# A change to a kernel

A Trainium2 kernel in Tile. Each change is traced through the code before it is run; then its result is given, and at the end why.

## The inputs

From the reference program:

~~~python
D_MODEL = 1024
BATCH = 1
SEQ = 512
DEPTH = 1
GRID_W = 64
CTX_LEN = 256
N_ADA = 6
HG_HEADS = 8
HG_DK = 128
HG_DV = 128
HG_CHUNK = 64
CONV_CH = 1024
CONV_K = 31
ATT_HEADS = 8
ATT_KV_HEADS = 4
ATT_GROUP = ATT_HEADS // ATT_KV_HEADS
HEAD_DIM = 128
ROPE_THETA = 10000.0
Q_BLOCK = 128
PEER_HEADS = 8
PEER_NKEYS = 128
PEER_EXPERTS = PEER_NKEYS * PEER_NKEYS
PEER_DQ = 256
PEER_TOPK = 16
PEER_BLOCK = 128
N_BRANCH = 3
EPS = 1e-6
ALPHA = (2 * DEPTH) ** 0.25
BETA = (8 * DEPTH) ** -0.25
IN_SPLITS = (
    ('hg_q', HG_HEADS * HG_DK),
    ('hg_f_fwd', HG_HEADS * HG_DK),
    ('hg_f_bwd', HG_HEADS * HG_DK),
    ('hg_i', HG_HEADS * HG_DV),
    ('hg_g', HG_HEADS * HG_DV),
    ('conv_glu', 2 * CONV_CH),
    ('att_q', ATT_HEADS * HEAD_DIM),
    ('att_k', ATT_KV_HEADS * HEAD_DIM),
    ('att_v', ATT_KV_HEADS * HEAD_DIM),
    ('merge_gate', N_BRANCH * D_MODEL),
)
IN_WIDTH = sum(w for _, w in IN_SPLITS)
_first_inputs = setup_inputs
~~~

The reference program's inputs, by name, type and shape:

~~~text
x: float32 [1, 512, 1024]
c: float32 [1, 1024]
ctx: float32 [1, 256, 1024]
c_ctx: float32 [1024]
w_ada: float32 [1, 1024, 6144]
b_ada: float32 [1, 6144]
w_in: float32 [1, 1024, 12288]
hg_lb_logits: float32 [1, 2, 1024]
hg_norm_g: float32 [1, 128]
w_hg_o: float32 [1, 1024, 1024]
conv_dw: float32 [1, 31, 1024]
conv_b: float32 [1, 1024]
conv_ln_g: float32 [1, 1024]
conv_ln_b: float32 [1, 1024]
w_conv_o: float32 [1, 1024, 1024]
att_qn_g: float32 [1, 128]
att_kn_g: float32 [1, 128]
w_att_o: float32 [1, 1024, 1024]
w_out: float32 [1, 1024, 1024]
ln1_g: float32 [1, 1024]
ln1_b: float32 [1, 1024]
peer_wq: float32 [1, 1024, 2048]
peer_k1: float32 [1, 128, 128]
peer_k2: float32 [1, 128, 128]
peer_u: float32 [1, 16384, 1024]
peer_v: float32 [1, 16384, 1024]
ln2_g: float32 [1, 1024]
ln2_b: float32 [1, 1024]
~~~

## The kernel

This version passes the check below. Parts that the changes do not touch are left out, as marked.

~~~python
from contextlib import ExitStack
import numpy as np
import concourse.bass as bass
import concourse.tile as tile
from concourse import mybir
from concourse.masks import make_identity
F32 = mybir.dt.float32
F32R = mybir.dt.float32r
I32 = mybir.dt.int32
U32 = mybir.dt.uint32
U8 = mybir.dt.uint8
BF16 = mybir.dt.bfloat16
F16 = mybir.dt.float16
GS = 2.0 ** 15
AF = mybir.ActivationFunctionType
ALU = mybir.AluOpType
AX = mybir.AxisListType
PSUM = bass.MemoryType.PSUM
T, TC, D, KT = 512, 256, 1024, 8
NB, NBC = T // 128, TC // 128
H = 8
NCAND = 50
TOPK = 16
EPS = 1e-6
ALPHA = 2 ** 0.25
TINY = float(np.finfo(np.float32).tiny)
LEVELS = (1, 2, 4, 8, 16, 32, 64)
Z_Q, Z_FF, Z_FB, Z_I, Z_G, Z_CA, Z_CG, Z_AQ, Z_AK, Z_AV, Z_MG = 0, 8, 16, 24, 32, 40, 48, 56, 64, 68, 72
# ... lines 29 to 31 left out
    def cols(w, n):
        w = w.reshape(KT, 128, w.shape[-1] // n, n)
        return np.ascontiguousarray(w.transpose(2, 1, 0, 3))
    def part(v):
        return np.ascontiguousarray(v.reshape(-1, 128).T)
# ... lines 37 to 78 left out
def body(tc, I, O):
    nc = tc.nc
    V, A, P, G = nc.vector, nc.scalar, nc.tensor, nc.gpsimd
    def dbg(name, src):
        if name in O:
            nc.sync.dma_start(O[name], src)
    def ap3(t, off, *dims):
        a = t[:]
        return bass.AP(tensor=a.tensor, offset=a.offset + off, ap=[list(a.ap[0])] + [list(d) for d in dims])
    def rowbc(src, n):
        return bass.AP(tensor=src.tensor, offset=src.offset, ap=[[0, 128], [1, n]])
    es = ExitStack()
    const = es.enter_context(tc.tile_pool(name="const", bufs=1))
    wes = ExitStack()
    wp = es.enter_context(tc.tile_pool(name="w", bufs=8))
    pms_ = ExitStack()
    pmm = pms_.enter_context(tc.tile_pool(name="pmm", bufs=3, space=PSUM))
    ident = const.tile([128, 128], F32, name="ident")
    make_identity(nc, ident)
    ones = const.tile([128, 1], F32, name="ones")
    V.memset(ones, 1.0)
    mhalf = const.tile([128, 8], F32, name="mhalf")
    V.memset(mhalf, -0.5)
    def wload(src, subs=(V, V), raw=None):
        raw = wp.tile([128, KT, 128], F32, name="wraw", bufs=3) if raw is None else raw
        nc.sync.dma_start(raw, src)
        his, los = [], []
        for i in range(2):
            r = raw[:, 4 * i:4 * i + 4, :]
            hi = wp.tile([128, 4, 128], F32R, name="whi")
            A.activation(hi, r, AF.Copy)
            lo = wp.tile([128, 4, 128], F32R, name="wlo")
            subs[i].tensor_sub(lo, r, hi.bitcast(F32))
            his.append(hi)
            los.append(lo)
        return his, los
    def split(hi, lo, src):
        A.activation(hi, src, AF.Copy)
        V.tensor_sub(lo, src, hi.bitcast(F32))
    def mm3(out, l, r, first, last):
        (lh, ll), (rh, rl) = l, r
        P.matmul(out, ll, rh, start=first, stop=False)
        P.matmul(out, lh, rl, start=False, stop=False)
        P.matmul(out, lh, rh, start=False, stop=last)
    def projT(out, w, x):
        for k in range(KT):
            mm3(out, [a[k // 4][:, k % 4, :] for a in w], [a[:, k, :] for a in x], k == 0, k == KT - 1)
    def pspow(out, ps, mul, tmp):
        V.tensor_scalar(tmp, ps, mul, EPS, op0=ALU.mult, op1=ALU.add)
        G.tensor_tensor(out, tmp, mhalf[:, :tmp.shape[-1]], op=ALU.pow)
    mod = const.tile([128, 48, 2], F32, name="mod")
    silc = const.tile([128, KT, 2], F32, name="silc")
    bada = const.tile([128, 48], F32, name="bada")
    cc = const.tile([128, KT, 2], F32, name="cc")
    nc.scalar.dma_start(cc, I['cc'])
    nc.scalar.dma_start(bada, I['b_ada'])
    A.activation(silc, cc, AF.Sigmoid)
    V.tensor_mul(silc, silc, cc)
    silp = const.tile([128, KT, 4], F32R, name="silp")
    V.tensor_copy(silp[:, :, 0:2], silc)
    V.tensor_sub(silp[:, :, 2:4], silc, silp[:, :, 0:2].bitcast(F32))
    comb = const.tile([128, 2], F32, name="comb")
    V.tensor_add(comb[:4, :], ident[:4, 0:2], ident[:4, 2:4])
    def ada_src(t, q_):
        return I['w_ada'][t, :, q_ * 2:q_ * 2 + 2, :].rearrange("p k (a e) -> p (k a) e", e=128)
    def ada(t, pool, row, rbufs, weights):
        ps = pmm.tile([128, 512], F32, name="mm")
        for q_ in range(4):
            his, los = weights(q_)
            for i in range(2):
                k = q_ * 2 + i
                hi, lo = [x[i].rearrange("p k e -> p (k e)") for x in (his, los)]
                P.matmul(ps[:4, :], silp[:, k, :], hi, start=k == 0, stop=False)
                P.matmul(ps[:2, :], silp[:, k, 0:2], lo, start=False, stop=k == KT - 1)
            if q_ < 3:
                yield
        row = pool.tile([128, 512], F32, name=row, bufs=rbufs)
        V.tensor_copy(row[:4, :], ps[:4, :])
        yield
        pt = pmm.tile([128, 4, 2], F32, name="mm")
        for i in range(4):
            P.matmul(pt[:, i, :], row[:4, i * 128:(i + 1) * 128], comb[:4, :], start=True, stop=True)
        V.tensor_tensor(mod[:, 4 * t:4 * t + 4, :], pt, bada[:, 4 * t:4 * t + 4, None].to_broadcast([128, 4, 2]), op=ALU.add)
        yield
    es1 = ExitStack()
    es2 = ExitStack()
    xp = es2.enter_context(tc.tile_pool(name="xp", bufs=1))
    xhl = [xp.tile([128, KT, T], F32R, name=n) for n in ("xh", "xl")]
    cxs = ExitStack()
    cx = cxs.enter_context(tc.tile_pool(name="cx", bufs=1))
    chl = [cx.tile([128, KT, TC], F32R, name=n) for n in ("ch", "cl")]
    css = ExitStack()
    cst = css.enter_context(tc.tile_pool(name="cst", bufs=1))
    masks = cst.tile([128, 7, 128], U8, name="masks")
    hgn = cst.tile([128, 1], F32, name="hgn")
    nc.scalar.dma_start(hgn, I['hg_g'])
    dw = cst.tile([128, KT, 31], F32, name="dw")
    nc.scalar.dma_start(dw, I['dw'])
    chan = {}
    for n in ('cb', 'clg', 'clb'):
        chan[n] = cst.tile([128, KT], F32, name=n)
        nc.scalar.dma_start(chan[n], I[n])
    hcs = ExitStack()
    hc = hcs.enter_context(tc.tile_pool(name="hc", bufs=1))
    og = hc.tile([128, H, T], F32, name="og")
    u = hc.tile([128, KT, T], F32, name="u")
    hs = ExitStack()
    hp = hs.enter_context(tc.tile_pool(name="hp", bufs=2))
    psc = hs.enter_context(tc.tile_pool(name="psc", bufs=2, space=PSUM))
    pms = hs.enter_context(tc.tile_pool(name="pms", bufs=3, space=PSUM))
    for half in range(2):
        ks = range(4 * half, 4 * half + 4)
        for t in (half, 2 + half):
            for _ in ada(t, hp, "sg", 2, lambda q_: wload(ada_src(t, q_), (V, V), hp.tile([128, KT, 128], F32, name=("F", "KS", "QP")[q_ % 3]))):
                pass
        V.tensor_scalar(mod[:, 8 + ks[0]:12 + ks[0], :], mod[:, 8 + ks[0]:12 + ks[0], :], 1.0, None, op0=ALU.add)
        for src, hl, j, n in (('xT', xhl, 0, T), ('cT', chl, 1, TC)):
            for k in ks:
                raw = hp.tile([128, T], F32, name="sg")
                nc.scalar.dma_start(raw[:, :n], I[src][:, k, :])
                xm = hp.tile([128, T], F32, name="KM")
                V.tensor_scalar(xm[:, :n], raw[:, :n], mod[:, 8 + k, j:j + 1], mod[:, k, j:j + 1], op0=ALU.mult, op1=ALU.add)
                split(hl[0][:, k, :], hl[1][:, k, :], xm[:, :n])
    mf = hp.tile([128, 7, 128], F32, name="F")
    nc.scalar.dma_start(mf, I['masks'])
    V.tensor_copy(masks, mf)
    lbl = cst.tile([128, 2, H], F32, name="lbl")
    nc.scalar.dma_start(lbl, I['lbl'])
    lbe = cst.tile([128, 2, H], F32, name="lbe")
    V.tensor_sub(lbe, lbl, lbl)
    A.activation(lbe, lbe, AF.Exp)
    lbp = cst.tile([128, 2, H], F32, name="lbp")
    V.reciprocal(lbp, lbe)
    V.tensor_mul(lbp, lbp, lbe)
    lb = cst.tile([128, 2, H], F32, name="lb")
    V.tensor_sub(lb, lbp, lbp)
    omlb = cst.tile([128, 2, H], F32, name="omlb")
    V.tensor_scalar(omlb, lb, -1.0, 1.0, op0=ALU.mult, op1=ALU.add)
    def gates(ps, h, d, f, k, n):
        s = hp.tile([128, T], F32, name="sg")
        A.activation(s[:, :n], ps, AF.Sigmoid)
        V.tensor_scalar(f, s[:, :n], omlb[:, d, h:h + 1], lb[:, d, h:h + 1], op0=ALU.mult, op1=ALU.add)
        V.tensor_scalar(f, f, TINY, None, op0=ALU.max)
        s = hp.tile([128, T], F32, name="sg")
        A.activation(s[:, :n], ps, AF.Sigmoid, scale=-1.0)
        V.tensor_scalar(k, s[:, :n], omlb[:, d, h:h + 1], None, op0=ALU.mult)
    def head(h, Vx, Vc):
        wq, wf, wb, wg = [wload(I['w_in'][z + h]) for z in (Z_Q, Z_FF, Z_FB, Z_G)]
        F = hp.tile([128, 2, T], F32, name="F")
        KS = hp.tile([128, 2, T], F32, name="KS")
        QP = hp.tile([128, 2, T], F32, name="QP")
        KT_ = hp.tile([128, 6, 128], F32, name="KTt")
        S = hp.tile([128, 2, NB, 128], F32, name="S")
        for d, w in ((0, wf), (1, wb)):
            ps = pmm.tile([128, T], F32, name="mm")
            projT(ps[:, :TC], w, chl)
            fc = hp.tile([128, TC], F32, name="fc")
            kc = hp.tile([128, TC], F32, name="kc")
            gates(ps[:, :TC], h, d, fc, kc, TC)
            sc = hp.tile([128, TC + 1], F32, name="scan")
            if d == 0:
                V.memset(sc[:, TC:TC + 1], 1.0)
                V.tensor_tensor_scan(ap3(sc, TC - 1, [-1, TC]), ap3(fc, TC - 1, [-1, TC]), ap3(fc, TC - 1, [-1, TC]),
                                     initial=1.0, op0=ALU.mult, op1=ALU.bypass)
                V.tensor_mul(kc, kc, sc[:, 1:])
            else:
                V.memset(sc[:, 0:1], 1.0)
                V.tensor_tensor_scan(sc[:, 1:], fc, fc, initial=1.0, op0=ALU.mult, op1=ALU.bypass)
                V.tensor_mul(kc, kc, sc[:, :TC])
            pt = pms.tile([128, NBC, 128], F32, name="ms")
            for b in range(NBC):
                P.transpose(pt[:, b, :], kc[:, b * 128:(b + 1) * 128], ident)
            kt = hp.tile([128, NBC, 128], F32, name="kct")
            A.activation(kt, pt, AF.Copy)
            ps = pms.tile([128, 128], F32, name="ms")
            for b in range(NBC):
                P.matmul(ps, kt[:, b, :], Vc[:, b, :], start=b == 0, stop=b == NBC - 1)
            V.tensor_copy(S[:, d, 0 if d == 0 else NB - 1, :], ps)
        for d, w in ((0, wf), (1, wb)):
            ps = pmm.tile([128, T], F32, name="mm")
            projT(ps, w, xhl)
            gates(ps, h, d, F[:, d, :], KS[:, d, :], T)
        ps = pmm.tile([128, T], F32, name="mm")
        projT(ps, wq, xhl)
        s = hp.tile([128, T], F32, name="sg")
        A.activation(s, ps, AF.Sigmoid)
        q = hp.tile([128, T], F32, name="q", bufs=1)
        V.tensor_mul(q, ps, s)
        for d in range(2):
            V.tensor_mul(QP[:, d, :], q, F[:, d, :])
        scT = hp.tile([128, NB, 128], F32, name="scT")
        KM = hp.tile([128, T], F32, name="KM")
        V.tensor_add(KM, KS[:, 0, :], KS[:, 1, :])
        ps = psc.tile([128, NB, 128], F32, name="sc")
# ... lines 273 to 276 left out
        for li, w_ in enumerate(LEVELS):
            n = T // w_
            KM = hp.tile([128, T], F32, name="KM")
            km4 = KM[:].rearrange("p (b x i) -> p b x i", x=2, i=w_)
            A.activation(km4, ap3(KS, 0, [2 * w_, n // 2], [T + w_, 2], [1, w_]), AF.Copy)
            ps = psc.tile([128, NB, 128], F32, name="sc")
# ... lines 283 to 290 left out
            nt = hp.tile([128, 2, n // 2], F32, name=f"tot{w_}", bufs=1)
            V.tensor_tensor(nt, ap3(tot, 0, [n, 2], [2, n // 2]), ap3(tot, 1, [n, 2], [2, n // 2]), op=ALU.mult)
            tot = nt
        for d in range(2):
            pt = pms.tile([128, 3, 128], F32, name="ms")
# ... lines 296 to 299 left out
        for d in range(2):
            for j in range(3):
                b = j if d == 0 else 3 - j
                nb = b + 1 if d == 0 else b - 1
                ps = pms.tile([128, 128], F32, name="ms")
                P.matmul(ps, KT_[:, 3 * d + b - d, :], Vx[:, b, :], start=True, stop=True)
                V.scalar_tensor_tensor(S[:, d, nb, :], S[:, d, b, :], tot[:, d, b:b + 1], ps, op0=ALU.mult, op1=ALU.add)
        oT = pms.tile([128, NB, 128], F32, name="ms")
# ... lines 308 to 312 left out
    def head_out(h, oT, wg):
        sq = hp.tile([128, T], F32, name="sg")
        A.activation(sq, oT, AF.Square)
        st = pms.tile([128, NB], F32, name="ms")
        for b in range(NB):
            P.matmul(st[:, b:b + 1], sq[:, b * 128:(b + 1) * 128], ones, start=True, stop=True)
        t1 = hp.tile([128, NB], F32, name="st1")
        rs = hp.tile([128, NB], F32, name="st2")
        pspow(rs, st, 1.0 / 128, t1)
        ps = pmm.tile([128, T], F32, name="mm")
        projT(ps, wg, xhl)
        s = hp.tile([128, T], F32, name="sg")
        A.activation(s, ps, AF.Sigmoid)
        V.scalar_tensor_tensor(s, ps, hgn, s, op0=ALU.mult, op1=ALU.mult)
        V.tensor_mul(s, oT, s)
        bc = pms.tile([128, NB, 128], F32, name="ms")
# ... lines 329 to 331 left out
    def conv(j):
        wg, wa = [wload(I['w_in'][z + j]) for z in (Z_CG, Z_CA)]
        ps = pmm.tile([128, T], F32, name="mm")
        projT(ps, wg, xhl)
        s = hp.tile([128, T], F32, name="sg")
        A.activation(s, ps, AF.Sigmoid)
        up = hp.tile([128, T + 30], F32, name="up")
        V.memset(up[:, :15], 0.0)
        V.memset(up[:, T + 15:], 0.0)
        ps = pmm.tile([128, T], F32, name="mm")
        projT(ps, wa, xhl)
        V.tensor_mul(up[:, 15:15 + T], ps, s)
        acc = u[:, j, :]
# ... lines 345 to 347 left out
    for h in range(H):
        w = wload(I['w_in'][Z_I + h])
        Vt = []
        for x, n in ((xhl, NB), (chl, NBC)):
            ps = pmm.tile([128, T], F32, name="mm")
            projT(ps[:, :n * 128], w, x)
            iT = hp.tile([128, T], F32, name="sg")
            A.activation(iT[:, :n * 128], ps[:, :n * 128], AF.Copy)
            pt = pms.tile([128, n, 128], F32, name="ms")
            for b in range(n):
                P.transpose(pt[:, b, :], iT[:, b * 128:(b + 1) * 128], ident)
            v = hp.tile([128, n, 128], F32, name=f"V{n}")
            A.activation(v, pt, AF.Copy)
            Vt.append(v)
        st = head(h, *Vt)
        conv(h)
        head_out(h, *st)
    hs.close()
    dbg('og', og)
    dbg('u', u)
    mx = ExitStack()
    mixp = mx.enter_context(tc.tile_pool(name="mixp", bufs=1, side="right"))
    mix = mixp.tile([128, KT, T], F32, name="mix")
    def merge(i, ohl, wname, pool, tmp="ms"):
        for j in range(KT):
            w = wload(I['w_in'][Z_MG + 8 * i + j])
            ps = pmm.tile([128, T], F32, name="mm")
            projT(ps, w, xhl)
            s = pool.tile([128, T], F32, name=tmp, bufs=2)
            A.activation(s, ps, AF.Sigmoid)
            w = wload(I[wname][j])
            ps = pmm.tile([128, T], F32, name="mm")
            projT(ps, w, ohl)
            if i == 0:
                V.tensor_mul(mix[:, j, :], ps, s)
            else:
                V.tensor_mul(s, ps, s)
                G.tensor_add(mix[:, j, :], mix[:, j, :], s)
    ms = ExitStack()
    mp = ms.enter_context(tc.tile_pool(name="mp", bufs=1))
    pst = ms.enter_context(tc.tile_pool(name="pst", bufs=2, space=PSUM))
    ohl = [mp.tile([128, KT, T], F32R, name=n) for n in ("ohi", "olo")]
    for j in range(KT):
        split(ohl[0][:, j, :], ohl[1][:, j, :], og[:, j, :])
    merge(0, ohl, 'w_hg_o', mp)
    def chan_mean(src, scale):
        st = pst.tile([128, NB], F32, name="st")
        for b in range(NB):
            for j in range(KT):
                P.matmul(st[:, b:b + 1], src[:, j, b * 128:(b + 1) * 128], ones, start=j == 0, stop=j == KT - 1)
        return st
    def bcast(cols):
        bc = pst.tile([128, NB, 128], F32, name="bc")
        for b in range(NB):
            P.matmul(bc[:, b, :], cols[:, b:b + 1].to_broadcast([128, 128]), ident, start=True, stop=True)
        return bc
    st = chan_mean(u, None)
    mu = mp.tile([128, NB], F32, name="mu")
    V.tensor_scalar(mu, st, 1.0 / D, None, op0=ALU.mult)
    bc = bcast(mu)
    sq = mp.tile([128, KT, T], F32, name="sq")
# ... lines 409 to 412 left out
    t1 = mp.tile([128, NB], F32, name="lt")
    rs = mp.tile([128, NB], F32, name="lrs")
    pspow(rs, st, 1.0 / D, t1)
    bc = bcast(rs)
    ohl = [mp.tile([128, KT, T], F32R, name=n) for n in ("ohi", "olo")]
    for j in range(KT):
# ... lines 419 to 421 left out
        s = mp.tile([128, T], F32, name="ms", bufs=2)
        A.activation(s, uj, AF.Sigmoid)
        V.tensor_mul(uj, uj, s)
        split(ohl[0][:, j, :], ohl[1][:, j, :], uj)
    merge(1, ohl, 'w_conv_o', mp)
    ms.close()
    hcs.close()
    css.close()
    pms_.close()
    oats = ExitStack()
    oat = oats.enter_context(tc.tile_pool(name="oat", bufs=1)).tile([128, H, T], F32, name="oat")
    ats = ExitStack()
    pmm = ats.enter_context(tc.tile_pool(name="pmm", bufs=2, space=PSUM))
    ap_ = ats.enter_context(tc.tile_pool(name="ap", bufs=2))
    pss = ats.enter_context(tc.tile_pool(name="pss", bufs=2, space=PSUM))
    ppt = ats.enter_context(tc.tile_pool(name="ppt", bufs=2, space=PSUM))
    cosT = ap_.tile([128, T], F32, name="cosT", bufs=1)
    sinT = ap_.tile([128, T], F32, name="sinT", bufs=1)
    swap = ap_.tile([128, 128], F32, name="swap", bufs=1)
    qng = ap_.tile([128, 2], F32, name="qng", bufs=1)
    for t_, n in ((cosT, 'cosT'), (sinT, 'sinT'), (swap, 'swap')):
        nc.scalar.dma_start(t_, I[n])
    nc.scalar.dma_start(qng[:, 0:1], I['att_qn_g'].rearrange("o d -> d o"))
    nc.scalar.dma_start(qng[:, 1:2], I['att_kn_g'].rearrange("o d -> d o"))
    identr = ap_.tile([128, 128], F32R, name="identr", bufs=1)
    V.tensor_copy(identr, ident)
    SC = 128 ** -0.5
    def square(ps, n):
        sq = ap_.tile([128, T], F32, name="asq", bufs=3)
        A.activation(sq[:, :n * 128], ps[:, :n * 128], AF.Square)
        return sq
    def stat(sq, n):
        st = pmm.tile([128, NB], F32, name="mm")
        for b in range(n):
            P.matmul(st[:, b:b + 1], sq[:, b * 128:(b + 1) * 128], ones, start=True, stop=True)
        t1 = ap_.tile([128, NB], F32, name="at", bufs=2)
        rs = ap_.tile([128, NB], F32, name="ars", bufs=5)
        pspow(rs[:, :n], st[:, :n], 1.0 / 128, t1[:, :n])
        return rs
    def rope(out, zg):
        rot = pmm.tile([128, T], F32, name="mm")
        P.matmul(rot, swap, zg, start=True, stop=True)
        r = ap_.tile([128, T], F32, name="asq", bufs=3)
        V.tensor_mul(r, rot, sinT)
        V.tensor_mul(out, zg, cosT)
        V.tensor_add(out, out, r)
    def bcast1(cols, n):
        bc = pmm.tile([128, NB, 128], F32, name="mm")
        for b in range(n):
            P.matmul(bc[:, b, :], cols[:, b:b + 1].to_broadcast([128, 128]), ident, start=True, stop=True)
        return bc[:].rearrange("p b t -> p (b t)")
    NS = NB + NBC
    ET = mybir.EngineType
    manual = {ET.PE, ET.DVE, ET.Activation, ET.Pool}
    order = ExitStack()
    order.enter_context(tc.manual_schedule(engines=manual))
    todo, ready = [], []
    ADA = {0: [4], 1: [5], 2: [6], 3: [7, 8, 9, 10, 11]}
    def want(z, *more):
        todo.extend([(I['w_in'][z], (G, G)) if isinstance(z, int) else (ada_src(z[0], q_), (G, G)) for z in (z,) + more
                     for q_ in range(1 if isinstance(z, int) else 4)])
    want(Z_AK, Z_AQ, Z_AV, Z_AQ + 1)
    for g in range(3):
        want((ADA[g][0],), Z_AK + g + 1, Z_AQ + 2 * g + 2, Z_AV + g + 1, Z_AQ + 2 * g + 3)
    want(*[(t,) for t in ADA[3]])
    def fetch_next(n=3):
        if todo and len(ready) < n:
            ready.append(wload(*todo.pop(0)))
    def feed():
        fetch_next(1)
        return ready.pop(0)
    kTs, Vas = {}, {}
    qT = [ap_.tile([128, T], F32R, name=n, bufs=1) for n in ("qh", "ql")]
    PT = [ap_.tile([128, NS, T], F32R, name=n, bufs=1) for n in ("PTh", "PTl")]
    SEG = ((xhl, NB, 0), (chl, NBC, NB))
    def key(g):
        kT = kTs[g] = [ap_.tile([128, T + TC], F32R, name=n) for n in ("kh", "kl")]
        w = feed()
        zs = []
        for x, n, o_ in SEG:
            ps = pmm.tile([128, T], F32, name="mm")
            for k in range(KT):
                mm3(ps[:, :n * 128], [a[k // 4][:, k % 4, :] for a in w], [a[:, k, :] for a in x], k == 0, k == KT - 1)
                if k == 3 and n == NB:
                    yield
            zg = ap_.tile([128, T], F32, name="zg", bufs=3)
            A.activation(zg[:, :n * 128], ps[:, :n * 128], AF.Copy, scale=qng[:, 1:2])
            zs.append((zg, square(ps, n)))
            yield
        rss = [stat(sq, n) for (x, n, o_), (zg, sq) in zip(SEG, zs)]
        yield
        for (x, n, o_), (zg, sq), rs in zip(SEG, zs, rss):
            k_ = ap_.tile([128, T], F32, name="qT", bufs=2)[:, :n * 128]
            if n == NB:
                rope(k_, zg)
                V.tensor_mul(k_, k_, bcast1(rs, n))
            else:
                V.tensor_mul(k_, zg[:, :n * 128], bcast1(rs, n)[:, :n * 128])
            sl = slice(o_ * 128, (o_ + n) * 128)
            split(kT[0][:, sl], kT[1][:, sl], k_)
            yield
    def value(g):
        Va = Vas[g] = [ap_.tile([128, NS, 128], F32R, name=n) for n in ("vh", "vl")]
        w = feed()
        vs = []
        for x, n, o_ in SEG:
            ps = pmm.tile([128, T], F32, name="mm")
            for k in range(KT):
                mm3(ps[:, :n * 128], [a[k // 4][:, k % 4, :] for a in w], [a[:, k, :] for a in x], k == 0, k == KT - 1)
                if k == 3 and n == NB:
                    yield
            vT = ap_.tile([128, T], F32, name="zg", bufs=3)
            A.activation(vT[:, :n * 128], ps[:, :n * 128], AF.Copy)
            vs.append(vT)
            yield
        for (x, n, o_), vT in zip(SEG, vs):
            pt = pmm.tile([128, NB, 128], F32, name="mm")
            for b in range(n):
                P.transpose(pt[:, b, :], vT[:, b * 128:(b + 1) * 128], ident)
            split(Va[0][:, o_:o_ + n, :], Va[1][:, o_:o_ + n, :], pt[:, :n, :])
            yield
    qs = {}
    def query(h):
        w = feed()
        ps = pmm.tile([128, T], F32, name="mm")
        for k in range(KT):
            mm3(ps, [a[k // 4][:, k % 4, :] for a in w], [a[:, k, :] for a in xhl], k == 0, k == KT - 1)
            if k % 2 and k < KT - 1:
                yield
        zg = ap_.tile([128, T], F32, name="zg", bufs=3)
        A.activation(zg, ps, AF.Copy, scale=qng[:, 0:1])
        sq = square(ps, NB)
        yield
        rs = stat(sq, NB)
        V.tensor_scalar(rs, rs, SC, None, op0=ALU.mult)
        yield
        qt = ap_.tile([128, T], F32, name="qT", bufs=2)
        rope(qt, zg)
        qs[h] = rs, qt
        yield
    def begin(h):
        split(qT[0], qT[1], qs[h][1])
    pb, sb = {}, {}
    def scores(h, b):
        S = sb[b] = pss.tile([128, T + TC], F32, name="S")
        for sl in (slice(0, T), slice(T, T + TC)):
            mm3(S[:, sl], [t_[:, b * 128:(b + 1) * 128] for t_ in qT], [t_[:, sl] for t_ in kTs[h // 2]], True, True)
    def softmax(h, b):
        rs = qs[h][0]
        S = sb.pop(b)
        m = ap_.tile([128, 1], F32, name="smax")
        V.tensor_reduce(m, S, axis=AX.X, op=ALU.max)
        V.tensor_scalar(m, m, rs[:, b:b + 1], -1.0, op0=ALU.mult, op1=ALU.mult)
        p_ = ap_.tile([128, T + TC], F32, name="P")
        sm = ap_.tile([128, 1], F32, name="ssum")
        A.activation(p_, S, AF.Exp, scale=rs[:, b:b + 1], bias=m, accum_out=sm)
        pb[b] = p_, sm
    def norm(h, b):
        p_, sm = pb[b]
        V.reciprocal(sm, sm)
        V.tensor_scalar(p_, p_, sm, None, op0=ALU.mult)
    def turn(b):
        p_ = pb.pop(b)[0]
        for q_ in range(2):
            pt = ppt.tile([128, 3, 128], F32, name="pt")
            for j in range(3):
                c = q_ * 3 + j
                P.transpose(pt[:, j, :], p_[:, c * 128:(c + 1) * 128], ident)
            o_ = [t_[:, q_ * 3:q_ * 3 + 3, b * 128:(b + 1) * 128] for t_ in PT]
            split(o_[0], o_[1], pt)
    def out(h):
        ps = pmm.tile([128, T], F32, name="mm")
        for s_ in range(NS):
            mm3(ps, [t_[:, s_, :] for t_ in Vas[h // 2]], [t_[:, s_, :] for t_ in PT], s_ == 0, s_ == NS - 1)
        A.activation(oat[:, h, :], ps, AF.Copy)
    def run(*gens):
        for g in gens:
            for _ in g:
                pass
    def go(*gens):
        for g in gens:
            next(g, None)
    def slot(n, early=(), late=(), end=(), pre=()):
        h, b = divmod(n, NB)
        if n + 1 < NB * H:
            softmax(*divmod(n + 1, NB))
        go(*pre)
        if n + 2 < NB * H:
            scores(*divmod(n + 2, NB))
        fetch_next()
        norm(h, b)
        if b == 0 and h:
            out(h - 1)
        go(*early)
        fetch_next()
        turn(b)
        go(*late)
        fetch_next()
        go(*end)
    def do(f, *x):
        f(*x)
        yield
    def adas(g):
        for t in ADA[g]:
            yield from ada(t, ap_, "asq", 3, lambda q_: feed())
    for _ in range(3):
        fetch_next()
    k_, qa, v_, qb = key(0), query(0), value(0), query(1)
    go(k_, k_, k_)
    fetch_next()
    go(qa, k_, qa, k_, qa, k_, qa)
    fetch_next()
    go(v_, qa, v_, qa)
    begin(0)
    go(v_)
    fetch_next()
    scores(0, 0)
    go(v_, qb, v_)
    softmax(0, 0)
    scores(0, 1)
    go(qb)
    for g in range(4):
        n = 8 * g
        a_ = adas(g)
        slot(n, (), (qb, qb))
        slot(n + 1, (qb, a_), (qb, a_), (do(begin, 2 * g + 1),))
        if g == 3:
            for i in range(2, 8):
                if i == 6:
                    order.close()
                slot(n + i, (a_,), (a_, a_), (), (a_,))
            run(a_)
            break
        k_, qa, v_ = key(g + 1), query(2 * g + 2), value(g + 1)
        slot(n + 2, (k_, a_), (k_,), (), (a_, a_))
        slot(n + 3, (k_,), (qa, qa))
        slot(n + 4, (), (qa, k_, qa))
        slot(n + 5, (qa, k_), (k_, qa, v_), (do(begin, 2 * g + 2),))
        qb = query(2 * g + 3)
        slot(n + 6, (v_,), (qb,), (), (v_,))
        slot(n + 7, (qb, v_), (v_,))
    out(H - 1)
    V.tensor_scalar(mod[:, 32:40, :], mod[:, 32:40, :], 1.0, None, op0=ALU.add)
    ats.close()
    pmm = wes.enter_context(tc.tile_pool(name="pmm", bufs=3, space=PSUM))
    m2s = ExitStack()
    m2 = m2s.enter_context(tc.tile_pool(name="m2", bufs=1))
    ohl = [m2.tile([128, KT, T], F32R, name=n) for n in ("ohi", "olo")]
    for j in range(KT):
        split(ohl[0][:, j, :], ohl[1][:, j, :], oat[:, j, :])
    merge(2, ohl, 'w_att_o', m2)
    m2s.close()
    oats.close()
    cxs.close()
    es2.close()
    dbg('mix', mix)
    ths = ExitStack()
    thp = ths.enter_context(tc.tile_pool(name="thp", bufs=1))
    thl = [thp.tile([128, KT, T], F32R, name=n) for n in ("th", "tl")]
    ops = ExitStack()
    op = ops.enter_context(tc.tile_pool(name="op", bufs=2))
    x1 = op.tile([128, NB, D], F32, name="x1", bufs=1)
    ptr = ops.enter_context(tc.tile_pool(name="ptr", bufs=3, space=PSUM))
    ohl = [op.tile([128, KT, T], F32R, name=n, bufs=1) for n in ("ohi", "olo")]
    for j in range(KT):
        split(ohl[0][:, j, :], ohl[1][:, j, :], mix[:, j, :])
    mx.close()
    x1p = es1.enter_context(tc.tile_pool(name="x1p", bufs=1, side="right"))
    thd = [x1p.tile([128, KT, T - 128], F32R, name=n) for n in ("thd", "tld")]
    ttok = x1p.tile([128, D], F32, name="ttok")
    x1d = tc.dram_tile([NB, 128, D], F32, name="x1d")
    lnr = [op.tile([128, D], F32, name=n, bufs=1) for n in ("l1g", "l1b")]
    nc.scalar.dma_start(lnr[0], rowbc(I['ln1_g'], D))
    nc.scalar.dma_start(lnr[1], rowbc(I['ln1_b'], D))
    for j in range(KT):
        w = wload(I['w_out'][j])
        ps = pmm.tile([128, T], F32, name="mm")
        projT(ps, w, ohl)
        xr = op.tile([128, T], F32, name="xr")
        nc.scalar.dma_start(xr, I['xT'][:, j, :])
        A.activation(xr, xr, AF.Copy, scale=ALPHA)
        y = op.tile([128, T], F32, name="y")
        V.scalar_tensor_tensor(y, ps, mod[:, 16 + j, 0:1], xr, op0=ALU.mult, op1=ALU.add)
        pt = ptr.tile([128, NB, 128], F32, name="pt")
        for b in range(NB):
            P.transpose(pt[:, b, :], y[:, b * 128:(b + 1) * 128], ident)
        A.activation(x1[:, :, j * 128:(j + 1) * 128], pt, AF.Copy)
    def layer_norm(xb, g_, b_, pool):
        st = pool.tile([128, 2, 6], F32, name="bst")
        for i in range(2):
            V.bn_stats(st[:, i, :], xb[:, i * 512:(i + 1) * 512])
        mv = pool.tile([128, 2], F32, name="bmv")
        V.bn_aggr(mv, st)
        rs = pool.tile([128, 1], F32, name="brs")
        pspow(rs, mv[:, 1:2], 1.0, mv[:, 1:2])
        V.tensor_scalar(xb, xb, mv[:, 0:1], rs, op0=ALU.subtract, op1=ALU.mult)
        V.tensor_mul(xb, xb, g_)
        V.tensor_add(xb, xb, b_)
    for b in range(NB):
        xb = x1[:, b, :]
        layer_norm(xb, lnr[0], lnr[1], op)
        nc.scalar.dma_start(x1d[b], xb)
        for q_ in range(2):
            pt = ptr.tile([128, NB, 128], F32, name="pt")
            for i in range(4):
                j = q_ * 4 + i
                P.transpose(pt[:, i, :], xb[:, j * 128:(j + 1) * 128], ident)
            tf = op.tile([128, 4, 128], F32, name="tf")
            for i in range(4):
                j = q_ * 4 + i
                V.tensor_scalar(tf[:, i, :], pt[:, i, :], mod[:, 32 + j, 0:1], mod[:, 24 + j, 0:1], op0=ALU.mult, op1=ALU.add)
            sl = (slice(None), slice(q_ * 4, q_ * 4 + 4), slice(b * 128, b * 128 + 128))
            split(thl[0][sl], thl[1][sl], tf)
            if b == 0:
                pt = ptr.tile([128, NB, 128], F32, name="pt")
                for i in range(4):
                    P.transpose(pt[:, i, :], tf[:, i, :], ident)
                A.activation(ttok[:, q_ * 512:(q_ + 1) * 512], pt, AF.Copy)
    dbg('x1', x1)
    dbg('ttok', ttok)
    ops.close()
    NS_ = H * TOPK
    TD = T - 128
    HI = 32
    GT = 8
    NA = 28
    NEG = -3.0e38
    order = ExitStack()
    order.enter_context(tc.manual_schedule(engines=manual))
    gap = es1.enter_context(tc.tile_pool(name="gap", bufs=1, side="right"))
    tks = ExitStack()
    tk = tks.enter_context(tc.tile_pool(name="tk", bufs=2))
    psk = tks.enter_context(tc.tile_pool(name="psk", bufs=4, space=PSUM))
    io8 = gap.tile([128, 128, GT], F16, name="io8")
    arun = gap.tile([128, HI, TD], F32, name="gt")
    exf = tk.tile([128, NB, H, TOPK], F32, name="exf", bufs=1)
    gat = tk.tile([128, NB, H, TOPK], F32, name="gat", bufs=1)
    keys = tk.tile([128, 2, 128], F32, name="keys", bufs=1)
    nc.sync.dma_start(keys, I['k12T'])
    iraw = tk.tile([128, 128], F32, name="iraw", bufs=1)
    nc.sync.dma_start(iraw, I['iota'])
    iotaf = tk.tile([128, NCAND, TOPK], F32, name="eq", bufs=4)
    nc.sync.dma_start(iotaf, I['iotac'].rearrange("p (c k) -> p c k", k=TOPK))
    iotac = tk.tile([128, NCAND, TOPK], BF16, name="iotac", bufs=1)
    vrows = I['v'].rearrange("(a b) d -> a b d", b=128)
    UV = {}
    def fetch(item):
        kind, i = item
        src = {'q': I['wq'], 'u': I['uT'], 'v': None}[kind]
        src = vrows[:, i, :] if kind == 'v' else src[i]
        if kind != 'q':
            src = src.rearrange("p (k e) -> p k e", e=128)
        UV[item] = wload(src, SUBS[kind])
    def activations(pool, name, i2, dst):
        ps = pool.tile([128, TD], F32, name=name)
        projT(ps, UV.pop(('u', i2)), thd)
        A.activation(dst, ps, AF.Gelu_apprx_tanh)
    AHEAD = [1, 3, 5]
    items = []
    for h in range(H):
        items += [('q', 2 * h), ('q', 2 * h + 1)]
        if h in AHEAD:
            items += [('u', AHEAD.index(h))]
    items += [('u', i) for i in range(len(AHEAD), NA)]
    SUBS = {'q': (G, G), 'u': (G, G)}
    pos = [0, 0]
    def ahead(n):
        while pos[0] < min(pos[1] + n, len(items)):
            fetch(items[pos[0]])
            pos[0] += 1
    late = []
    def next_item(pool, name):
        if pos[1] == len(items):
            return
        ahead(3)
# ... lines 797 to 800 left out
        else:
            ps = pool.tile([128, T], F32, name=name)
            projT(ps, UV.pop((kind, i)), thl)
            qT = tk.tile([128, T], F32, name="pq")
            A.activation(qT, ps, AF.Copy)
        while late:
            late.pop()()
        if kind == 'q':
            def scores():
                sc = psk.tile([128, NB, 128], F32, name="sk")
                for b in range(NB):
                    P.matmul(sc[:, b, :], qT[:, b * 128:(b + 1) * 128], keys[:, i % 2, :], start=True, stop=True)
                score[i] = sc
            late.append(scores)
    score = {}
    ahead(2)
# ... lines 817 to 821 left out
    def equal(h, b, cf, pay):
        eb = tk.tile([128, NCAND, TOPK], BF16, name="eb", bufs=4)
        V.tensor_tensor(eb, iotac, cf[:, b:b + 1, :].to_broadcast([128, NCAND, TOPK]), op=ALU.is_equal)
        return h, b, eb, pay
    def pick(h, b, eb, pay):
        eq = tk.tile([128, NCAND, TOPK], F32, name="eq", bufs=4)
        G.tensor_tensor(eq, eb, pay[:, b, :, None].to_broadcast([128, NCAND, TOPK]), op=ALU.mult)
        return h, b, eq
    def total(h, b, eq):
        if b % 2:
            V.tensor_reduce(exf[:, b, h, :], eq[:].rearrange("p c k -> p k c"), axis=AX.X, op=ALU.add)
        else:
            for k in range(TOPK):
                ej = tk.tile([128, NCAND], F32, name="ej")
                A.activation(ej, eq[:, :, k], AF.Copy, accum_out=exf[:, b, h, k:k + 1])
    stage = [[], [], []]
    def decodes():
        new, stage[0] = stage[0][:2], stage[0][2:]
        for x in stage[2]:
            total(*x)
        stage[2] = [pick(*x) for x in stage[1]]
        stage[1] = [equal(*x) for x in new]
    def best(a_, i_, src, wk):
        R = range(NB)
        for b in R:
            V.max(a_[:, b, :8], src[:, b, :])
        for b in R:
            V.max_index(i_[:, b, :8], a_[:, b, :8], src[:, b, :])
        for b in R:
            V.match_replace(out=wk[:, b, :], in_to_replace=a_[:, b, :8], in_values=src[:, b, :], imm_value=NEG)
        for b in R:
            V.max(a_[:, b, 8:], wk[:, b, :])
        for b in R:
            V.max_index(i_[:, b, 8:], a_[:, b, 8:], wk[:, b, :])
    def best_keys(h, s_, vv, ix):
        wk = tk.tile([128, NB, 128], F32, name="wk", bufs=1)
        best(vv[:, s_], ix[:, s_], score.pop(2 * h + s_), wk)
    next_item(pmm, "mm")
    for h in range(H):
        vv = tk.tile([128, 2, NB, TOPK], F32, name="vv")
        ii = tk.tile([128, 2, NB, TOPK], F32, name="ii")
        ix = tk.tile([128, 2, NB, TOPK], U32, name="ix")
        next_item(pmm, "mm")
        best_keys(h, 0, vv, ix)
        decodes()
        for _ in range(2 if h in AHEAD else 1):
            next_item(pmm, "mm")
        best_keys(h, 1, vv, ix)
        decodes()
        V.tensor_copy(ii, ix)
        V.tensor_scalar(ii[:, 0], ii[:, 0], 128.0, None, op0=ALU.mult)
        cand = tk.tile([128, NB, NCAND], F32, name="cand")
        pay = tk.tile([128, NB, NCAND], F32, name="pay")
# ... lines 875 to 883 left out
        ci = tk.tile([128, NB, TOPK], U32, name="ci")
        best(top, ci, cand, cand)
        cf = tk.tile([128, NB, TOPK], BF16, name="cf")
        V.tensor_copy(cf, ci)
        stage[0] += [(h, b, cf, pay) for b in range(NB)]
    TR = [3, 2, 2, 2]
    for n in TR[:2]:
        for _ in range(n):
            next_item(pmm, "mm")
        decodes()
    sm = tk.tile([128, NB, H], F32, name="gsum", bufs=1)
# ... lines 895 to 897 left out
    V.tensor_reduce(sm, gat, axis=AX.X, op=ALU.add)
    V.reciprocal(sm, sm)
    V.tensor_tensor(gat, gat, sm[:, :, :, None].to_broadcast([128, NB, H, TOPK]), op=ALU.mult)
    for n in TR[2:]:
        for _ in range(n):
            next_item(pmm, "mm")
        decodes()
    dbg('exf', exf)
    dbg('gat', gat)
    idx0 = x1p.tile([128, NS_], I32, name="idx0")
    g0 = x1p.tile([128, NS_], F32, name="g0")
    islot = x1p.tile([128, 2, TD], F16, name="islot")
    gslot = x1p.tile([128, 2, TD], F16, name="gslot")
    ei = tk.tile([128, NB - 1, NS_], I32, name="ei", bufs=1)
    V.tensor_copy(ei, exf[:, 1:].rearrange("p b h k -> p b (h k)"))
    e2 = tk.tile([128, 2, NB - 1, NS_], I32, name="e2", bufs=1)
    V.tensor_scalar(e2[:, 0], ei, 7, None, op0=ALU.logical_shift_right)
    V.tensor_scalar(e2[:, 1], ei, 127, None, op0=ALU.bitwise_and)
    ef = tk.tile([128, 2, NB - 1, NS_], F32, name="ef", bufs=1)
    V.tensor_copy(ef, e2)
    for b in range(1, NB):
        pt = psk.tile([128, 3, 128], F32, name="sk")
# ... lines 920 to 924 left out
        gr = tk.tile([128, 128], F32, name="gr")
# ... lines 926 to 929 left out
    V.tensor_copy(g0, gat[:, 0].rearrange("p h k -> p (h k)"))
    tks.close()
    ths.close()
    pes = ExitStack()
    pp = pes.enter_context(tc.tile_pool(name="pp", bufs=2))
    pgs = ExitStack()
    pg = pgs.enter_context(tc.tile_pool(name="pg", bufs=2, space=PSUM))
    ysb = pp.tile([128, D], F32, name="ysb", bufs=1)
    act = pp.tile([128, NS_], F32, name="act", bufs=1)
    class Gates:
        def __init__(self, c, gt, t0, pool):
            self.c, self.gt, self.t0, self.pool, self.ops = c, gt, t0, pool, []
        def onehots(self, u_):
            t1, c = self.t0 + u_ * GT, self.c
            o1 = pp.tile([128, 128, GT], F16, name="o1")
            V.tensor_tensor(o1, io8, islot[:, 0:1, t1:t1 + GT].to_broadcast([128, 128, GT]), op=ALU.is_equal)
            o2 = pp.tile([128, HI, GT], F16, name="o2", bufs=1)
            V.tensor_tensor(o2, io8[:, c * HI:(c + 1) * HI, :], islot[:, 1:2, t1:t1 + GT].to_broadcast([128, HI, GT]),
                            op=ALU.is_equal)
            o3 = pp.tile([128, 2, HI, GT], F16, name="o3")
            V.tensor_tensor(o3, o2[:, None].to_broadcast([128, 2, HI, GT]),
                            gslot[:, :, None, t1:t1 + GT].to_broadcast([128, 2, HI, GT]), op=ALU.mult)
            self.ops.append((o1, o3))
        def products(self, u_):
            if u_ == 0:
                self.ps = self.pool.tile([128, 2 * GT, HI], F32, name="pa")
            o1, o3 = self.ops[u_]
            for i in range(GT):
                for j in range(2):
                    P.matmul(self.ps[:, u_ * GT + i, :], o1[:, :, i], o3[:, j, :, i], start=j == 0, stop=j == 1)
        def copy(self):
            o = self.gt[:, :, self.t0:self.t0 + 2 * GT].rearrange("p i t -> p t i")
            A.activation(o, self.ps, AF.Copy, scale=1.0 / GS)
    steps = TD // (2 * GT)
    def gate_steps(c, pool):
        gt = gap.tile([128, HI, TD], F32, name="gt") if c % 2 else pp.tile([128, HI, TD], F32, name="gt", bufs=1)
        return gt, [Gates(c, gt, 2 * GT * i, pool) for i in range(steps)]
    gt0, build = gate_steps(0, pg)
    def parts():
        while pos[1] < len(items):
# ... lines 970 to 972 left out
            ps = pmm.tile([128, T], F32, name="mm")
            w = UV.pop(('u', i2))
            for k in range(KT):
                mm3(ps[:, :TD], [a[k // 4][:, k % 4, :] for a in w], [a[:, k, :] for a in thd], k == 0, k == KT - 1)
                if k % 2 and k < KT - 1:
                    yield
            A.activation(arun[:, i2, :], ps[:, :TD], AF.Gelu_apprx_tanh)
            yield
    run = parts()
    for x in build:
        for u_ in range(2):
            x.onehots(u_)
            next(run, None)
            x.products(u_)
        x.copy()
    SUBS.update(u=(V, V), v=(V, G))
    ph = {}
    def halves(i2, a_):
        ph[i2] = [pp.tile([128, TD], F32R, name=n) for n in ("ph", "pl")]
        split(ph[i2][0], ph[i2][1], a_)
    def gate(i0, i1):
        V.tensor_mul(gt0[:, i0:i1, :], gt0[:, i0:i1, :], arun[:, i0:i1, :])
# ... lines 995 to 998 left out
    fetch(('v', 1))
    for _ in run:
        pass
    pgs.close()
    wes.close()
    pacc = pes.enter_context(tc.tile_pool(name="pacc", bufs=1, space=PSUM))
    pa = pes.enter_context(tc.tile_pool(name="pa", bufs=2, space=PSUM))
    acc = [pacc.tile([128, 512], F32, name=f"acc{i}") for i in range(2 * (NB - 1))]
    rows = {}
    def row(n):
        if n < 2 * NS_:
            r = pp.tile([128, D], F32, name="raw", bufs=3)
            G.indirect_dma_start(out=r, out_offset=None, in_=I['u'] if n < NS_ else I['v'],
                                 in_offset=bass.IndirectOffsetOnAxis(ap=idx0[:, n % NS_:n % NS_ + 1], axis=0))
            rows[n] = r
# ... lines 1014 to 1016 left out
    def gather_step():
# ... lines 1018 to 1026 left out
        elif s_ == 0:
            V.tensor_scalar(ysb, r, act[:, 0:1], None, op0=ALU.mult)
        else:
            V.scalar_tensor_tensor(ysb, r, act[:, s_:s_ + 1], ysb, op0=ALU.mult, op1=ALU.add)
        row(n + 3 - 1)
        gathered[0] += 1
    NT = 128
    chunk = {0: gt0}
    gates = {}
    budget = [2.7 if i < NA else 4.9 for i in range(NT)]
    GC = 25
    rho = (3 * GC + NS_ * 2.4) / sum(budget) * 1.03
    spent = [0.0, 0.0]
    begun, copies = [], []
    def products():
        while begun:
            x = begun.pop(0)
            x.products(0)
            x.products(1)
            copies.append(x)
    def flush():
        while copies:
            copies.pop(0).copy()
    def gate_step():
        products()
        x = build.pop(0)
        x.onehots(0)
        x.onehots(1)
        begun.append(x)
    for i in range(NT):
        c = i // HI
        if i % HI == 0 and c + 1 < NT // HI:
            chunk[c + 1], build = gate_steps(c + 1, pa)
            built = 0
        spent[0] += budget[i]
        todo = []
        if c + 1 < NT // HI:
            S0 = 0 if c else (NA + 3) // 4
            cb = budget[c * HI:(c + 1) * HI]
            want = min(1.0, sum(cb[S0:i % HI + 1]) / sum(cb[S0:HI - 2])) * steps
# ... lines 1067 to 1075 left out
        def some(n):
            for f in todo[:n]:
                f()
            del todo[:n]
        n = i + 1
        if NA <= n < NT:
            if n + 1 < NT:
                fetch(('u', n + 1))
            a_ = pp.tile([128, TD], F32, name="a")
            ps = pa.tile([128, TD], F32, name="pa")
# ... lines 1086 to 1113 left out
    fin = pp.tile([128, HI, TD], F32, name="gt", bufs=1)[:].rearrange("p i t -> p (i t)")
# ... lines 1115 to 1118 left out
    for q_ in range(2):
        ps = pa.tile([128, 4, 128], F32, name="pa")
# ... lines 1121 to 1123 left out
    for b in range(NB):
        xb, y = fin[3 + b], fin[7 + b]
        nc.sync.dma_start(xb, x1d[b])
        st = pp.tile([128, 2, 6], F32, name="bst")
# ... lines 1128 to 1132 left out
        mv = pp.tile([128, 2], F32, name="bmv")
        V.bn_aggr(mv, st)
        rs = pp.tile([128, 1], F32, name="brs")
# ... lines 1136 to 1146 left out
def kernel(**inputs):
# ... lines 1148 to 1150 left out
    arrays, I = {}, {}
    for name, a in host_layout(inputs).items():
        arrays[f"in_{name}_dram"] = a
        I[name] = nc.dram_tensor(f"in_{name}_dram", a.shape, mybir.dt.from_np(a.dtype), kind="ExternalInput").ap()
    out = nc.dram_tensor("out_0_dram", (NB, 128, D), F32, kind="ExternalOutput").ap()
# ... lines 1156 to 1160 left out
~~~

## The check

Each version is built for the chip and then run in the instruction-level simulator with its race detector on. The run must end, and the outputs must be finite and agree with the reference within bounds. A version can fail by a data race, a semaphore race, a deadlock, NaN or inf, wrong values, a read of memory that it has not written, or a refusal by the build. The simulator fills memory that was never written with NaN and refuses most reads of bytes that still belong to an earlier tile. Tile gives a tile its slot at its first write; tiles of one tag take their slots in the order in which the code first writes them, while other ready work may be reordered; a deadlock over slots is found when the kernel is built.

## Change 1, to the kernel above

~~~diff
--- before.py
+++ after.py
@@ -476,14 +476,17 @@
     order = ExitStack()
     order.enter_context(tc.manual_schedule(engines=manual))
     todo, ready = [], []
-    ADA = {0: [4], 1: [5], 2: [6], 3: [7, 8, 9, 10, 11]}
-    def want(z, *more):
-        todo.extend([(I['w_in'][z], (G, G)) if isinstance(z, int) else (ada_src(z[0], q_), (G, G)) for z in (z,) + more
-                     for q_ in range(1 if isinstance(z, int) else 4)])
+    ADA = {0: [4, 6], 1: [5, 7], 2: [8], 3: [9]}
+    def want(*zs):
+        todo.extend([(I['w_in'][z], (G, G)) if isinstance(z, int) else (ada_src(z[0], q_), (G, G)) if isinstance(z, tuple) else (z, (V, G))
+                     for z in zs for q_ in range(4 if isinstance(z, tuple) else 1)])
     want(Z_AK, Z_AQ, Z_AV, Z_AQ + 1)
     for g in range(3):
         want((ADA[g][0],), Z_AK + g + 1, Z_AQ + 2 * g + 2, Z_AV + g + 1, Z_AQ + 2 * g + 3)
+        if g < 2:
+            want((ADA[g][1],))
     want(*[(t,) for t in ADA[3]])
+    want(*[Z_MG + 16 + j for j in range(KT)])
     def fetch_next(n=3):
         if todo and len(ready) < n:
             ready.append(wload(*todo.pop(0)))
@@ -618,6 +621,9 @@
         go(*late)
         fetch_next()
         go(*end)
+    def chain(gens):
+        for g in gens:
+            yield from g
     def do(f, *x):
         f(*x)
         yield
@@ -640,17 +646,35 @@
     softmax(0, 0)
     scores(0, 1)
     go(qb)
+    sg = []
+    def mgate(j):
+        w = feed()
+        ps = pmm.tile([128, T], F32, name="mm")
+        for k in range(KT):
+            mm3(ps, [a[k // 4][:, k % 4, :] for a in w], [a[:, k, :] for a in xhl], k == 0, k == KT - 1)
+            if k % 2 and k < KT - 1:
+                yield
+        s = ap_.tile([128, T], F32, name=("zg", "qT", "asq")[j % 3 if j < 6 else (0, 2)[j - 6]], bufs=(3, 2, 3)[j % 3 if j < 6 else (0, 2)[j - 6]])
+        A.activation(s, ps, AF.Sigmoid)
+        sg.append(s)
+        yield
+    ohl = ([None] * KT, [None] * KT)
     for g in range(4):
         n = 8 * g
         a_ = adas(g)
         slot(n, (), (qb, qb))
         slot(n + 1, (qb, a_), (qb, a_), (do(begin, 2 * g + 1),))
         if g == 3:
+            m_ = chain([mgate(j) for j in range(KT)])
+            for h in range(2):
+                for i, nm in ((0, "kh"), (1, "kl")) if h == 0 else ((0, "vh"), (1, "vl")):
+                    t_ = ap_.tile([128, T + TC] if h == 0 else [128, NS, 128], F32R, name=nm)
+                    ohl[i][h] = t_[:, :T] if h == 0 else t_[:, :NB, :].rearrange("p n e -> p (n e)")
             for i in range(2, 8):
-                if i == 6:
-                    order.close()
-                slot(n + i, (a_,), (a_, a_), (), (a_,))
-            run(a_)
+                slot(n + i, (m_, m_), (m_, m_), (), (a_, a_) if i == 2 else (a_, m_) if i == 3 else (m_, m_))
+            for h in range(2):
+                split(ohl[0][h], ohl[1][h], oat[:, h, :])
+            run(a_, m_)
             break
         k_, qa, v_ = key(g + 1), query(2 * g + 2), value(g + 1)
         slot(n + 2, (k_, a_), (k_,), (), (a_, a_))
@@ -658,20 +682,31 @@
         slot(n + 4, (), (qa, k_, qa))
         slot(n + 5, (qa, k_), (k_, qa, v_), (do(begin, 2 * g + 2),))
         qb = query(2 * g + 3)
-        slot(n + 6, (v_,), (qb,), (), (v_,))
-        slot(n + 7, (qb, v_), (v_,))
+        slot(n + 6, (v_,), (qb, a_), (), (v_,))
+        slot(n + 7, (a_, qb, v_), (a_, v_), (), (a_,))
+    want(*[I['w_att_o'][j] for j in range(KT)])
     out(H - 1)
+    fetch_next()
+    fetch_next()
     V.tensor_scalar(mod[:, 32:40, :], mod[:, 32:40, :], 1.0, None, op0=ALU.add)
+    PT = [ap_.tile([128, NS, T], F32R, name=n, bufs=1) for n in ("PTh", "PTl")]
+    for h in range(2, H):
+        for i in range(2):
+            ohl[i][h] = PT[i][:, h - 2, :]
+        split(ohl[0][h], ohl[1][h], oat[:, h, :])
+    for j in range(KT):
+        w = feed()
+        ps = pmm.tile([128, T], F32, name="mm")
+        for k in range(KT):
+            mm3(ps, [a[k // 4][:, k % 4, :] for a in w], [a[k] for a in ohl], k == 0, k == KT - 1)
+            if k % 3 == 1:
+                fetch_next()
+        V.tensor_mul(sg[j], ps, sg[j])
+        G.tensor_add(mix[:, j, :], mix[:, j, :], sg[j])
+    order.close()
     ats.close()
+    oats.close()
     pmm = wes.enter_context(tc.tile_pool(name="pmm", bufs=3, space=PSUM))
-    m2s = ExitStack()
-    m2 = m2s.enter_context(tc.tile_pool(name="m2", bufs=1))
-    ohl = [m2.tile([128, KT, T], F32R, name=n) for n in ("ohi", "olo")]
-    for j in range(KT):
-        split(ohl[0][:, j, :], ohl[1][:, j, :], oat[:, j, :])
-    merge(2, ohl, 'w_att_o', m2)
-    m2s.close()
-    oats.close()
     cxs.close()
     es2.close()
     dbg('mix', mix)
@@ -693,6 +728,7 @@
     lnr = [op.tile([128, D], F32, name=n, bufs=1) for n in ("l1g", "l1b")]
     nc.scalar.dma_start(lnr[0], rowbc(I['ln1_g'], D))
     nc.scalar.dma_start(lnr[1], rowbc(I['ln1_b'], D))
+    late = [ada(t, op, "xr", 2, lambda q_, t=t: wload(ada_src(t, q_))) for t in (10, 11)]
     for j in range(KT):
         w = wload(I['w_out'][j])
         ps = pmm.tile([128, T], F32, name="mm")
@@ -719,6 +755,8 @@
         V.tensor_add(xb, xb, b_)
     for b in range(NB):
         xb = x1[:, b, :]
+        for _ in range(3 - b % 2):
+            next(late[b // 2])
         layer_norm(xb, lnr[0], lnr[1], op)
         nc.scalar.dma_start(x1d[b], xb)
         for q_ in range(2):
~~~

### Trace

1. Hunks, in order.
- The `ADA` table becomes `{0:[4,6],1:[5,7],2:[8],3:[9]}`. `want` takes ints, tuples and APs, and the list now has second ada items and eight `Z_MG+16+j` weights.
- `chain` is a new generator helper.
- `mgate` takes `mm` in PSUM and leaves `sg[j]` in tags `zg`, `qT` and `asq`. `ohl` borrows `kh`/`kl` and `vh`/`vl` tiles. The g=3 loop interleaves `m_`, and `order.close()` moves later.
- Slots n+6 and n+7 get extra `a_` steps.
- The tail runs `w_att_o` inside `ats`, with a second `PTh`/`PTl` pair. The `m2` pool and `merge(2, ...)` go.
- `late` holds ada 10 and 11 in pool `op`, tag `xr`, stepped in the layer-norm loop.

2. Does each `feed()` still meet its own weight? For g=0 the queue is ada4 ×4, AK+1, AQ+2, AV+1, AQ+3, ada6 ×4. Calls: slot 1 makes two `a_` feeds. Slot 2 makes two in `pre`, then `k_` feeds AK+1. Slot 3 late feeds `qa` with AQ+2, slot 5 late feeds `v_` with AV+1, and slot 6 late runs `qb` (AQ+3) and then `a_` (ada6 q0). Slot 7 takes q1, q2 and q3. The orders agree. For g=3, ada9's four feeds are finished in slot 26 `pre`, before the first `m_` step. This matches.

3. How many steps does `ada` need? It yields after q0, q1 and q2, then after the row copy, which follows q3, then after the `mod` write. That is five `next` calls. Two items need ten. Calls on `a_` for g=0: slot 1 two, slot 2 three, slot 6 one, slot 7 three (`pre`, `early`, `late`). The total is nine. Call 6 leaves the finished ada4 and runs ada6 q0. Call 9 runs q3 and the row copy. The tenth call, which holds the `pt` matmuls and `V.tensor_tensor(mod[:, 4 * t:4 * t + 4, :], ...)`, is never made, because `a_ = adas(g)` rebinds the name at g=1.

4. Does any other line write those columns? t=6 is mod 24..27 and, by the same count at g=1, t=7 is mod 28..31. The early adas cover 0..15, and the scale-plus-one lines cover 8..15 and 32..39. The layer-norm loop reads `mod[:, 24 + j, 0:1]` for j=0..7. Those are unwritten bytes of a `const` tile, a real fault that would show late in the run.

5. PSUM slots of tag `mm` inside `ats`: `pmm` has `bufs=2`. The two `S` tiles are 768×4 = 3072 bytes, so two banks each, four in all. `ppt` has two banks and `pmm` two, so all eight banks are used. Which generators hold an `mm` tile across a yield?
- `query` holds one from step 1 until the Square in step 4.
- `ada` holds `ps` from q0 until the row copy.
- `value` holds one between steps 1 and 2.

6. Hand run from slot n+5 at g=0.
- Slot 5 late: `v_` step 1 takes a tile.
- Slot 6 `pre`: `v_` step 2 finishes that tile. Early: `v_` step 3 takes a tile for the context segment and copies it out.
- Slot 6 late: `qb` step 1 writes k=0,1 into a tile, X. Then `a_` runs ada6 q0 and writes a tile, Y.
- Slot 7 `pre`: `a_` q1, accumulating in Y.
- Slot 7 early: `a_` q2 in Y; `qb` step 2 writes k=2,3 in X; `v_` step 4 executes `pt = pmm.tile([128, NB, 128], F32, name="mm")` and `P.transpose(pt[:, b, :], ...)`.

At that transpose both slots are taken. X is freed only after `qb` step 4, which slot 8 late issues. Y is freed only after q3 and the row copy, in slot 7 late.

7. Can the scheduler run those later matmuls first? The region is under `tc.manual_schedule(engines=manual)`, with PE, DVE, Activation and Pool in `manual`, and `order.close()` comes after the tail. These engines therefore keep code order by the evident purpose of that context. The transpose on PE waits for a slot whose release needs PE matmuls behind it: a cycle. Even the first writes of the tag must follow code order. The earlier text had `slot(n + 7, (qb, v_), (v_,))` with only X live, so one slot remained for `pt`; slot 1 had `qb` and `a_` and no third holder. The extra ada is what makes three.

8. Is g=3 in similar trouble? At slot 27 `pre`, `m_` holds one tile and ada's `pt` takes the other briefly. At slot 28 `out(6)` uses the second beside a held `mgate` tile. Two holders at most, so this fits.

9. `sg` tiles: j=0,3,6 use `zg` (three slots), j=1,4 `qT` (two), j=2,5,7 `asq` (three). The ada9 row in `asq` is written in slot 26 before any of them and read in slot 27 `pre`; j=2's tile can take another slot. `begin(7)` in slot 25 has consumed the last `qT`. Slots suffice.

10. Borrowed tiles: the fifth `kh` replaces group 2's keys, last read by scores of head 5, and the fifth `vh` replaces group 2's values, last read in `out(5)` at slot 24. Both are written by the splits after slot 31. The second `PTh` is written after `out(7)`, whose call precedes the rebinding of `PT`. Nothing there is wrong.

11. Weight slots in the tail: the current weight plus three ready ones make eight `whi` tiles against `bufs=8`, which fits. `mgate` needs 32 steps and receives 4+5+24 = 33.

12. `late`: b=0 makes three calls and b=1 two, five per ada, so no StopIteration. Row `xr` is 512 wide, as T is, and `pmm` there has three slots.

13. Ranking: the three-holder cycle on `mm` lies in code order on the manually ordered PE, and the slot allocation meets it while building, before any simulated read of `mod` 24..31. The missing tenth step would otherwise give a read of unwritten memory. The forecast is a deadlock over the `mm` slots at slot 7, with the unwritten `mod` columns as the fallback failure.

Verdict before the run: it deadlocks (chance of passing: 3 in 100).

### Result

The version deadlocked.

~~~text
DeadlockException: Deadlock detected!
Tile mm_7594 (needed by I-7595, InstMatmult from kernel.py::543) is waiting for a slot of tag 'mm' (without tag= or offset=, a tile's tag is its name) of pool 'pmm' (bufs=2); all of that tag's slots are held by mm_7533, mm_7540.
Tile wraw_7747 (needed by I-7748, InstDMACopy from kernel.py::104) is waiting for a slot of tag 'wraw' (without tag= or offset=, a tile's tag is its name) of pool 'w' (bufs=3); all of that tag's slots are held by wraw_7601, wraw_7634, wraw_7657.
If the tiles on a line above must be live at the same time, raise bufs= for their tag or give some of them another tag.
  line 1194, in kernel: with tile.TileContext(nc) as tc:
~~~

## Trying a fix

Step 6 found this: mm_7594 is the transpose tile `pt`; mm_7533 and mm_7540 are its X and Y, filling `bufs=2`. The wraw_7747 line is the backlog. The second ada needs another place, in steps and in `want`, and the tenth call of step 3.

~~~diff
--- before.py
+++ after.py
@@ -483,7 +483,5 @@
     want(Z_AK, Z_AQ, Z_AV, Z_AQ + 1)
     for g in range(3):
-        want((ADA[g][0],), Z_AK + g + 1, Z_AQ + 2 * g + 2, Z_AV + g + 1, Z_AQ + 2 * g + 3)
-        if g < 2:
-            want((ADA[g][1],))
+        want((ADA[g][0],), Z_AK + g + 1, *[(t,) for t in ADA[g][1:]], Z_AQ + 2 * g + 2, Z_AV + g + 1, Z_AQ + 2 * g + 3)
     want(*[(t,) for t in ADA[3]])
     want(*[Z_MG + 16 + j for j in range(KT)])
@@ -678,11 +676,11 @@
             break
         k_, qa, v_ = key(g + 1), query(2 * g + 2), value(g + 1)
-        slot(n + 2, (k_, a_), (k_,), (), (a_, a_))
-        slot(n + 3, (k_,), (qa, qa))
+        slot(n + 2, (k_, a_), (k_, a_), (), (a_, a_))
+        slot(n + 3, (k_, a_), (a_, a_, qa, qa), (), (a_,))
         slot(n + 4, (), (qa, k_, qa))
         slot(n + 5, (qa, k_), (k_, qa, v_), (do(begin, 2 * g + 2),))
         qb = query(2 * g + 3)
-        slot(n + 6, (v_,), (qb, a_), (), (v_,))
-        slot(n + 7, (a_, qb, v_), (a_, v_), (), (a_,))
+        slot(n + 6, (v_,), (qb,), (), (v_,))
+        slot(n + 7, (qb, v_), (v_,))
     want(*[I['w_att_o'][j] for j in range(KT)])
     out(H - 1)
~~~

From the end of slot n+2 to `qa` in n+3 only the second ada holds `mm`, beside one passing key tile. Ten calls complete both adas before `out` in n+4, and the feed order matches `want`. `asq` peaks at three: two key squares and the row. Weights peak at four: the key's and three ready. The borrowed tiles and tail of step 10, which the build had not reached, are the remaining risk. Chance of passing: 85 in 100.

The patched version passed the check.

The pass confirms that the three-holder stall is gone; the patched version was not run on a chip. The patch cures the fault by moving the second ada's steps to calls where it is the only generator beside the key. It gives up the ada steps beside `value` and `qb` in slots n+6 and n+7, but keeps two adas in groups 0 and 1. "Both adas" does not fit group 2, which has one. No run tested the added tenth call alone. The printed code shows no other place to mend.

## Why change 1 failed

A tile that must wait for a slot must not need, for that slot's release, instructions that have to come after its own first write, whether later in the kept order of the same engine or through other engines that wait on them. The deadlock message gives the slot rule, and `manual_schedule` with PE in `manual` gives the order. Before the change `qb` alone held an `mm` tile across these calls, so `value` had the second slot.

The second fault is a generator left short of its last step: what that step writes stays unwritten, and a later read of it fails.

On a chip. The build stops while the instructions are being ordered, so no program exists and nothing reaches a chip.

The trace in hindsight. Steps 5 to 7 decided it: two `mm` slots, held by `qb` and the second ada, when `value` needs a third.

Step 8 is false in "At slot 27 `pre`, `m_` holds one tile and ada's `pt` takes the other briefly". Slot 26 gives `m_` four calls, which complete `mgate(0)`, and slot 27 `pre` is `(a_, m_)`, so `m_` holds none when `pt` is taken. Its limit of two holders stands.

Step 5's list of generators that hold an `mm` tile across a yield is incomplete: `key` holds one between its steps 1 and 2, and `mgate` holds one from its step 1 until the Sigmoid in its step 4. Neither is open at the transpose in slot n+7 at g=0, so the forecast is unaffected.

The missing tenth `a_` call, which leaves `mod` 24..31 unwritten, follows from the code, but no run showed it, because the build stopped first. The patched version makes ten calls in groups 0 and 1, and its pass agrees with steps 9 to 12 on the borrowed tiles, the tail and `late`.

To carry over. When a generator that keeps a PSUM tile across yields gets extra steps in a manually ordered region, count at each call every open tile of that tag against `bufs`, and check that the total calls cover all its steps.
